# A change to a kernel

A Trainium2 kernel in Tile. Each change is traced through the code before it is run; then its result is given, and at the end why.

## The inputs

From the reference program:

~~~python
D_MODEL = 1024
BATCH = 1
SEQ = 1024
DEPTH = 1
DEC_BATCH = 1
DEC_SEQ = 32
PAST_LEN = 512
CHUNK = 64
N_HEADS = 16
HEAD_DIM = 64
ATTN_WIDTH = N_HEADS * HEAD_DIM
CONV_WIDTH = D_MODEL
CONV_K = 31
CONV_HIST = CONV_K - 1
Q_BLOCK = 128
EPS = 1e-6
OFF_Q = 0
OFF_K = OFF_Q + ATTN_WIDTH
OFF_V = OFF_K + ATTN_WIDTH
OFF_F = OFF_V + ATTN_WIDTH
OFF_GA = OFF_F + N_HEADS
OFF_UA = OFF_GA + ATTN_WIDTH
OFF_UB = OFF_UA + CONV_WIDTH
OFF_GB = OFF_UB + CONV_WIDTH
OFF_MA = OFF_GB + CONV_WIDTH
OFF_MB = OFF_MA + D_MODEL
IN_WIDTH = OFF_MB + D_MODEL
kernel_name = "fox_conformer_gated_hybrid_step"
_drawn_inputs = setup_inputs
def setup_inputs(seed: int = 0) -> dict:
    key = jax.random.key(seed)
    ks = jax.random.split(key, 20)
    nrm = lambda k, shape, scale: jax.random.normal(k, shape, jnp.float32) * scale
    return {
        "x_prompt": nrm(ks[0], (BATCH, SEQ, D_MODEL), 1.0),
        "x_sample": nrm(ks[1], (DEC_BATCH, DEC_SEQ, D_MODEL), 1.0),
        "cache_k": nrm(ks[2], (DEPTH, DEC_BATCH, PAST_LEN, N_HEADS, HEAD_DIM), 1.0),
        "cache_v": nrm(ks[3], (DEPTH, DEC_BATCH, PAST_LEN, N_HEADS, HEAD_DIM), 1.0),
        "cache_logf": jax.nn.log_sigmoid(nrm(ks[4], (DEPTH, DEC_BATCH, PAST_LEN, N_HEADS), 1.0) + 2.5),
        "state_conv": nrm(ks[5], (DEPTH, DEC_BATCH, CONV_HIST, CONV_WIDTH), 0.5),
        "norm_g": 1.0 + nrm(ks[6], (DEPTH, D_MODEL), 0.02),
        "w_in": nrm(ks[7], (DEPTH, D_MODEL, IN_WIDTH), D_MODEL ** -0.5),
        "b_f": jax.random.uniform(ks[8], (DEPTH, N_HEADS), jnp.float32, 1.0, 4.0),
        "q_g": 1.0 + nrm(ks[9], (DEPTH, HEAD_DIM), 0.02),
        "k_g": 1.0 + nrm(ks[10], (DEPTH, HEAD_DIM), 0.02),
        "w_dw": nrm(ks[11], (DEPTH, CONV_K, CONV_WIDTH), CONV_K ** -0.5),
        "b_dw": nrm(ks[12], (DEPTH, CONV_WIDTH), 0.02),
        "ln_g": 1.0 + nrm(ks[13], (DEPTH, CONV_WIDTH), 0.02),
        "ln_b": nrm(ks[14], (DEPTH, CONV_WIDTH), 0.02),
        "w_pa": nrm(ks[15], (DEPTH, ATTN_WIDTH, D_MODEL), ATTN_WIDTH ** -0.5),
        "w_pb": nrm(ks[16], (DEPTH, CONV_WIDTH, D_MODEL), CONV_WIDTH ** -0.5),
        "w_out": nrm(ks[17], (DEPTH, D_MODEL, D_MODEL), D_MODEL ** -0.5),
    }
def setup_inputs(seed=0):
    import zlib
    import numpy as np
    out = dict(_drawn_inputs(seed))
    spreads = {}
    factors = {'cache_logf': 6.42, 'q_g': 8.0, 'b_dw': 7.667, 'ln_g': 8.0, 'ln_b': 8.0}
    for name, (base, spread) in spreads.items():
        noise = np.random.default_rng([zlib.crc32(name.encode()), seed]).standard_normal(out[name].shape)
        drawn = base * np.exp(spread * noise) if base else spread * noise
        out[name] = __import__('jax').numpy.asarray(drawn.astype(out[name].dtype))
    for name, factor in factors.items():
        out[name] = (out[name] * factor).astype(out[name].dtype)
    return out
~~~

## The kernel

This version passes the check below. Parts that the changes do not touch are left out, as marked.

~~~python
from contextlib import ExitStack
import numpy as np
import concourse.bass as bass
import concourse.tile as tile
from concourse import mybir
F32 = mybir.dt.float32
F32R = mybir.dt.float32r
BF16 = mybir.dt.bfloat16
AF = mybir.ActivationFunctionType
ALU = mybir.AluOpType
AX = mybir.AxisListType
D = 1024
T = 1024
TS = 32
TT = T + TS
# ... lines 16 to 18 left out
KT = 8
# ... lines 20 to 24 left out
LNEXP = "natural_log_exp_and_others"
R_U, R_V, R_T, R_S = 0.3, 0.25, 0.3, 0.15
HB = 264
HT = 2 * HB
# ... lines 29 to 32 left out
VC = 260
GROUPS = ("ua", "ub", "ga", "ma", "k", "q", "gb", "mb")
OUTW = ("pb", "pa", "out")
WIDX = {(g, f): i * 8 + f for i, g in enumerate(GROUPS + OUTW) for f in range(8)}
V_NG, V_BDW, V_LNG, V_LNB, V_QG, V_KG, V_WDW, V_BF = 0, 8, 16, 24, 32, 33, 34, 282
# ... lines 38 to 42 left out
def build(tc, xT, xt, wv, wf, ckT, cv, clT, stT, vec, cst, yT, kT, vO, lfO, cpT, csT):
    nc = tc.nc
    es = ExitStack()
    PS = bass.MemoryType.PSUM
    def pool(name, bufs=1, stack=es, **kw):
        return stack.enter_context(tc.tile_pool(name=name, bufs=bufs, reuse_waits="tile", **kw))
# ... lines 49 to 56 left out
    s_g = {g: dram.tile([8, 128, TT], F32, name=f"s_{g}") for g in ("ma", "mb", "ga", "gb")}
# ... lines 58 to 61 left out
    cp = pool("cp")
# ... lines 63 to 65 left out
    rawp = []
    wps = []
    def f32(ap):
        return ap.bitcast(F32)
    def load_raw(key, offset=2000):
        with tc.high_priority(offset=offset):
            rawp.append(rawp.pop(0))
            raw = rawp[-1].tile([128, KT, 128], F32, name="raw", tag="raw", bufs=1)
            nc.sync.dma_start(raw, wf[WIDX[key]])
        return raw
    def split_w(raw, offset=2000):
        with tc.high_priority(offset=offset):
            wh = wps[0].tile([128, KT, 128], F32R, name="wh", tag="wh")
            nc.scalar.copy(wh, raw)
            wl = wps[0].tile([128, KT, 128], F32R, name="wl", tag="wl")
            for k0, k1 in WSP:
                nc.gpsimd.tensor_sub(wl[:, k0:k1, :], raw[:, k0:k1, :], f32(wh[:, k0:k1, :]))
        return wh, wl
    def mms(ps, w, rh, rl, sl, kts=range(KT), first=True, last=True):
        wh, wl = w
        n, N = 0, 3 * len(kts)
        for kt in kts:
            for a, b in ((wh, rh), (wl, rh), (wh, rl)):
                nc.tensor.matmul(ps, a[:, kt, :], b(kt, sl), start=(first and n == 0), stop=(last and n == N - 1))
# ... lines 90 to 93 left out
    chores = []
    pace = {"tick": 0, "n": 0, "rate": 0.0, "credit": 0.0}
    def later(n, fn):
        pace["n"] += 1
        late.append((pace["tick"] + n, pace["n"], fn))
        late.sort(key=lambda e: e[:2])
    def beat():
        pace["tick"] += 1
        while late and late[0][0] <= pace["tick"]:
            late.pop(0)[2]()
        if taps or chores:
            pace["credit"] += pace["rate"]
        while pace["credit"] >= 0 and (taps or chores):
            if chores:
                cost, fn = chores.pop(0)
                fn()
            else:
                cost = taps.pop(0)() or 1.0
            pace["credit"] -= cost
    plan = []
    split = {}
# ... lines 115 to 122 stand in the diff
        for c in range(3):
            ps = pspool.tile([128, CH], F32, name="pj", tag="pj")
            for kt in range(KT):
                mms(ps, w, rh, rl, csl(c), range(kt, kt + 1), kt == 0, kt == KT - 1)
                beat()
                if (c, kt) == (0, 5) and not split:
                    fetch()
                if kt < KT - 1:
                    yield False
            with tc.high_priority(offset=4000):
                evac(c, csl(c), ps)
            yield True
    def proj(*a):
        for _ in steps(*a):
            pass
    xp = pool("xp")
    xh = xp.tile([128, KT, TT], F32R, name="xh", tag="h")
    xl = xp.tile([128, KT, TT], F32R, name="xl", tag="l")
    X = lambda kt, sl: xh[:, kt, sl]
    XL = lambda kt, sl: xl[:, kt, sl]
    pps = ExitStack()
    pq = pool("pq", 1, stack=pps, space=PS)
    pjA = pool("pjA", 4, stack=pps, space=PS)
    class Banks:
        n = 0
        def tile(self, *a, **k):
            self.n += 1
            return (pq if self.n % 5 == 4 else pjA).tile(*a, **k)
    pj = Banks()
    st = pool("st", 2, stack=pps, space=PS)
    tr = pool("tr", 1, stack=pps, space=PS)
    pcv = ExitStack()
    cvp = pool("cvp", 2, stack=pcv, side="right")
    pwp = ExitStack()
    wps.append(pool("wp", 2, stack=pwp, side="right"))
    rawp.append(wps[0])
    us = {}
    taps = []
    pend = []
    def pump(n):
        for _ in range(min(n, len(taps))):
            taps.pop(0)()
    PCS = ((0, T, 0), (T + 30, TS, T))
# ... lines 166 to 172 stand in the diff
                pm = st.tile([128, 512], F32, name="psh", tag="st")
                for a, b in pieces(c * CH, CH):
                    o = slice(b.start - 30, b.stop - 30)
                    nc.tensor.matmul(pm[:, a], ones, y[:, o], start=True, stop=True)
                nc.scalar.mul(shift[:, csl(c)], pm[:, :CH], 1.0 / 128)
        nc.sync.dma_start(s_m, shift)
        sides["shift"] = shift
    def kept(f, y):
        nc.sync.dma_start(s_y[f, :, :T], y[:, :T])
        nc.sync.dma_start(s_y[f, :, T:], y[:, T + 30:])
    def from_shift(f, y):
        shift = sides["shift"]
        for o, n, a in PCS:
            nc.vector.tensor_sub(y[:, o:o + n], y[:, o:o + n], shift[:, a:a + n])
    def into_sums(f, y):
        for o, n, a in PCS:
# ... lines 189 to 202 left out
    def conv_taps(f):
        u = us.pop(f)
        def tap(i):
            w = vec_t[:, V_WDW + f * KC + i:V_WDW + f * KC + i + 1]
            if i == 0:
                y = sides["y", f] = cvp.tile([128, CW], F32, name="y", tag="y")
# ... lines 209 to 216 left out
        taps.extend(items[:4] + pend + items[4:])
# ... lines 218 to 222 left out
    def u_tile(f):
        while f > 1 and ("done", f - 2) not in sides:
            pump(1)
        u = us[f] = cvp.tile([128, UW], F32, name="u", tag="u")
# ... lines 227 to 234 left out
    def u_steps(f, pj):
        u = u_tile(f)
        def ev_ub(c, sl, ps):
            for a, b in pieces(c * CH, CH):
                nc.scalar.copy(u[:, b], ps[:, a])
# ... lines 240 to 245 left out
        for g, ev in (("ub", ev_ub), ("ua", ev_ua)):
            for _ in steps((g, f), X, XL, pj, ev):
                yield
        u_done(f)
    def u_proj(*a, **k):
        for _ in u_steps(*a, **k):
            pass
    xi = ExitStack()
    xip = pool("xip", 1, stack=xi, side="right")
    vec_t = cp.tile([128, NV], F32, name="vec_t")
# ... lines 256 to 261 left out
    order = ExitStack()
    E = mybir.EngineType
    order.enter_context(tc.manual_schedule(engines={E.PE, E.DVE, E.Activation}))
    raws = [xip.tile([128, KT, 128], F32, name="raw0", tag="raw0", bufs=2) for _ in range(2)]
    with tc.high_priority(offset=9000):
# ... lines 267 to 269 left out
        nc.sync.dma_start(raws[0], wf[WIDX["ub", 0]])
        nc.sync.dma_start(vec_t, vec)
        nc.sync.dma_start(raws[1], wf[WIDX["ua", 0]])
# ... lines 273 to 282 left out
    eps_t = cp.tile([128, 1], F32, name="eps_t")
    nc.vector.memset(eps_t, EPS)
    ident = cp.tile([128, 128], F32, name="ident")
    smask = cp.tile([128, TS], F32, name="smask")
    cmask = cp.tile([128, 128], F32, name="cmask")
    bones = cp.tile([128, 128], F32R, name="bones", tag="ob")
    qg8 = cp.tile([128, 1], F32, name="qg8")
    qs_t = cp.tile([128, 8, TS], F32, name="qs_t")
    ks_t = cp.tile([128, 8, TS], F32, name="ks_t")
    os_t = cp.tile([128, 8, TS], F32, name="os_t")
    rs9 = cp.tile([128, 9], F32, name="rs9")
    cq = cp.tile([128, 4], F32, name="cq")
    nc.vector.memset(rs9, 1.0)
    nc.scalar.preload_act_table_set(LNEXP)
# ... lines 297 to 300 left out
    half = slice(0, D // 2), slice(D // 2, D)
    rows = lambda t: min(128, TT - 128 * t)
    def squares(t, act=True, sl=slice(0, D), acc=None):
        r = rows(t)
        acc = rs9[:r, t:t + 1] if acc is None else acc
        sq = xip.tile([128, D], F32, name="sq", tag="sq", bufs=2)[:r, sl]
        x = xtok[t][:r, sl]
        if act:
            nc.scalar.activation(sq, x, AF.Square, accum_out=acc)
        else:
            nc.vector.scalar_tensor_tensor(sq, x, 1.0, x, op0=ALU.mult, op1=ALU.mult, accum_out=acc)
# ... lines 312 to 318 left out
    def scale(t, h, pool=False):
        r = rows(t)
        x, f = xtok[t][:r, half[h]], rs9[:r, t:t + 1]
# ... lines 322 to 326 left out
    def x_split(c, ws, u, jobs):
        o, n = XCH[c]
        sl = slice(o, o + n)
        pss = [pj.tile([128, 512], F32, name="pj", tag="pj") for _ in range(2)]
        def project(kt):
            for w, ps in zip(ws, pss):
                mms(ps[:, :n], w, X, XL, sl, range(kt, kt + 1), kt == 0, kt == KT - 1)
            if kt == KT - 1:
                for a, b in pieces(o, n):
                    nc.scalar.copy(u[:, b], pss[0][:, a])
# ... lines 337 to 342 left out
        for kt in range(KT):
            pt = tr.tile([128, 512], F32, name="ptx", tag="tr") if kt % 3 == 2 else st.tile([128, 512], F32, name="ptx", tag="st")
            for j in range((n + 127) // 128):
                r = min(128, n - 128 * j)
                nc.tensor.transpose(pt[:, 128 * j:128 * j + r],
                                    xtok[o // 128 + j][:r, 128 * kt:128 * kt + 128], ident[:r, :r])
            nc.scalar.mul(xh[:, kt, sl], pt[:, :n], vcol(V_NG, kt))
            nc.vector.scalar_tensor_tensor(xl[:, kt, sl], pt[:, :n], vcol(V_NG, kt), f32(xh[:, kt, sl]),
# ... lines 351 to 353 left out
            behind.append(lambda kt=kt: project(kt))
            if len(behind) > 2:
                behind.pop(0)()
# ... lines 357 to 359 left out
    ws0 = [[xip.tile([128, KT, 128], F32R, name=a, tag=a, bufs=2) for a in ("wh0", "wl0")] for _ in range(2)]
    def high(i, p):
        ks = slice(*WSP[p])
        nc.scalar.copy(ws0[i][0][:, ks, :], raws[i][:, ks, :])
    def low(i, p, eng):
        ks = slice(*WSP[p])
        eng.tensor_sub(ws0[i][1][:, ks, :], raws[i][:, ks, :], f32(ws0[i][0][:, ks, :]))
    part = cp.tile([128, 1], F32, name="part")
    squares(0)
    squares(1, sl=half[0])
    squares(1, False, half[1], part)
    nc.vector.tensor_add(rs9[:, 1:2], rs9[:, 1:2], part)
    step = root(0, 2)
    high(0, 0)
    step()
    scale(0, 0)
    scale(1, 0, True)
    scale(1, 1, True)
    scale(0, 1)
    high(1, 0)
    low(0, 0, nc.vector)
    steps_of = {}
    def rooted(t0, nt):
        steps_of[t0] = root(t0, nt)
    def consts():
        nc.vector.tensor_copy(smask, cst_t[:, C_SM:C_SM + TS])
# ... lines 386 to 392 stand in the diff
        1: [lambda: high(1, 1), lambda: low(1, 1, V), lambda: high(0, 2), lambda: low(0, 2, G)],
        2: [lambda: high(1, 2), lambda: low(1, 2, G), lambda: squares(2)],
        3: [lambda: squares(3), lambda: squares(4, False)],
        4: [lambda: rooted(2, 3)],
        5: [lambda: steps_of[2](), lambda: scale(2, 0), lambda: scale(3, 0, True), lambda: scale(4, 0)],
        6: [lambda: scale(3, 1, True), lambda: scale(2, 1)],
        7: [lambda: scale(4, 1)]})
    x_split(1, ws0, u0, {
        0: [lambda: squares(5), lambda: squares(6, False)],
        1: [lambda: squares(7)],
        2: [lambda: squares(8)],
        3: [lambda: rooted(5, 4)],
        4: [lambda: steps_of[5](), lambda: scale(5, 0), lambda: scale(6, 0, True)],
        5: [lambda: scale(7, 0), lambda: scale(8, 0), lambda: scale(6, 1, True)],
        6: [lambda: scale(5, 1), lambda: scale(7, 1)],
        7: [lambda: scale(8, 1)]})
    x_split(2, ws0, u0, {1: [fetch], 3: [consts], 5: [fetch]})
# ... lines 410 to 417 stand in the diff
    pvw = ExitStack()
    vp = pool("vp", 2, stack=pvw, side="right")
    xsm = vp.tile([128, KT, TS], F32, name="xsm", bufs=1)
    nc.vector.tensor_add(xsm, f32(xh[:, :, T:]), f32(xl[:, :, T:]))
    def split_v(c):
        wh2, wl2, raws2 = [], [], []
        for hf in range(2):
            with tc.high_priority(offset=1500):
                raw = vp.tile([128, 4, VC], F32, name="vraw", tag="vraw", bufs=2)
                nc.sync.dma_start(raw, wv[c, :, hf * 4:hf * 4 + 4, :])
                wh = vp.tile([128, 4, VC], F32R, name="vwh", tag="vwh", bufs=4)
                nc.scalar.copy(wh, raw)
                wl = vp.tile([128, 4, VC], F32R, name="vwl", tag="vwl", bufs=4)
                for k in (0, 2):
                    nc.gpsimd.tensor_sub(wl[:, k:k + 2, :], raw[:, k:k + 2, :], f32(wh[:, k:k + 2, :]))
            wh2.append(wh)
            wl2.append(wl)
            raws2.append(raw)
        def running():
            ps = pj.tile([128, 512], F32, name="pjs", tag="pj")
# ... lines 438 to 441 left out
            pace["credit"] -= 1.3
            later(4, lambda: gathered(ps))
        def gathered(ps):
            v4 = vp.tile([TS, 4, VC], F32, name="v4", tag="v4", bufs=1)
            for j in range(4):
                nc.scalar.copy(v4[:, j, :], ps[32 * j:32 * j + 32, :VC])
            vs = vp.tile([TS, VC], F32, name="vs", tag="vs", bufs=1)
# ... lines 449 to 452 left out
        later(14, running)
        return wh2, wl2
    pace["rate"] = R_U
    u_proj(1, pj)
    for c in range(4):
        if c == 2:
            while ("done", 0) not in sides:
# ... lines 460 to 463 left out
            later(6, shifted)
        pace["rate"] = R_V
        wh2, wl2 = split.pop(("v", c))
        for t in range(8):
            ps = pj.tile([128, 512], F32, name="pjv", tag="pj")
            n = 0
            for kt in range(KT):
                sl = slice(t * 128, t * 128 + 128)
                wh, wl = wh2[kt // 4][:, kt % 4, :], wl2[kt // 4][:, kt % 4, :]
                for a, b in ((xh[:, kt, sl], wh), (xl[:, kt, sl], wh), (xh[:, kt, sl], wl)):
# ... lines 474 to 476 left out
            if t == 2:
                fetch()
            vf = vp.tile([128, 256], F32, name="vf", tag="vf", bufs=6)
            nc.scalar.copy(vf, ps[:, :256])
            vb = vp.tile([128, 4, 128], F32R, name="vb", tag="vb", bufs=5)
            nc.scalar.copy(vb[:, :, 0:64], ps[:, :256].rearrange("p (h d) -> p h d", h=4))
            nc.scalar.copy(z[:, t, 4 * c:4 * c + 4], ps[:, 256:260])
            nc.sync.dma_start(vO[t * 128:t * 128 + 128, 256 * c:256 * c + 256], vf)
            def low(ps=ps, vb=vb, t=t, c=c):
                nc.vector.tensor_sub(vb[:, :, 64:128], ps[:, :256].rearrange("p (h d) -> p h d", h=4),
                                     f32(vb[:, :, 0:64]))
                nc.sync.dma_start(s_v[t, :, 4 * c:4 * c + 4, :], f32(vb))
            later(3, low)
    pvw.close()
    pst = ExitStack()
    pt = pool("pt", 1, stack=pst)
# ... lines 493 to 518 stand in the diff
        if e:
            pairs += [("ub", e, "ua", e)]
        if i == 5:
            pairs += [("gb", 4, "gb", 5)]
    pairs += [("gb", 6, "gb", 7)] + [("ga", f, "ga", f + 1) for f in range(0, 8, 2)]
    NP = len(pairs)
    BP = 56
    LEAD = 22
    W = {}
    S0 = [0]
    def at(t, fn):
        later(t - pace["tick"], fn)
    def raws_of(i):
        if i >= NP:
            return
        g, f, g2, f2 = pairs[i]
        with tc.high_priority(offset=2500):
            w = W[i] = {}
            for a, key in (("a", (g, f)), ("b", (g2, f2))):
                w[a] = pw.tile([128, KT, 128], F32, name="raw" + a, tag="raw" + a, bufs=2)
                nc.sync.dma_start(w[a], wf[WIDX[key]])
            w["a11"], w["a12"] = w["a"][:, 0:4, :], w["a"][:, 4:8, :]
            w["a21"], w["a22"] = w["b"][:, 0:4, :], w["b"][:, 4:8, :]
    def w_sum(i, dst, x, y, own=None):
        w = W[i]
        if own:
            w[dst] = pw.tile([128, 4, 128], F32, name=own, tag=own)
        else:
# ... lines 547 to 553 stand in the diff
            wl = pw.tile([128, 4, 128], F32R, name="swl", tag="swl", bufs=4)
            nc.gpsimd.tensor_sub(wl, raw, f32(wh))
        W[i][k] = wh, wl
    def prepare(i):
        if i >= NP:
            return
        s = S0[0] + i * BP
# ... lines 561 to 571 stand in the diff
    def x_block(k0, s):
        return tuple((lambda kt, c, a=a: a[:, k0 + kt, s.start + c * HB:s.start + c * HB + HB]) for a in (xh, xl))
# ... lines 574 to 613 stand in the diff
        return ap.rearrange("p (c n) -> p c n", c=2)
    def tile_t():
        return ev.tile([128, HT], F32, name="t", tag="t", bufs=3)
    def mul_u(u, half, a, b):
        if half:
            nc.vector.tensor_mul(u[:, 30 + HT:30 + T], a[:, :T - HT], b[:, :T - HT])
            nc.vector.tensor_mul(u[:, 60 + T:60 + T + TS], a[:, T - HT:], b[:, T - HT:])
        else:
            nc.vector.tensor_mul(u[:, 30:30 + HT], a, b)
    class Gates:
        def __init__(self, s, g, f, g2, f2):
            self.rows = (g, f), (g2, f2)
            self.fn = AF.Silu if g[0] == "g" else None
        def block(self, r, half, put):
            t = tile_t()
            put(t)
            g, f = self.rows[r]
            if self.fn is not None:
                nc.scalar.activation(t, t, self.fn)
            nc.sync.dma_start(s_g[g][f, :, HI if half else LO], t)
        def c11(self, b):
            t = tile_t()
            if self.fn is None:
                nc.scalar.copy(two(t), b)
            else:
                nc.scalar.activation(two(t), b, self.fn)
            g, f = self.rows[0]
            nc.sync.dma_start(s_g[g][f, :, LO], t)
    class Inputs:
# ... lines 643 to 645 left out
        def block(self, r, half, put):
            if not half:
                self.u = u = u_tile(self.f)
                put(u[:, 30:30 + HT])
                nc.vector.tensor_mul(u[:, 30:30 + HT], u[:, 30:30 + HT], self.sig)
                return
            t = tile_t()
            put(t)
            if r:
                self.ua = t
                return
            nc.scalar.activation(t, t, AF.Sigmoid)
            def end():
                mul_u(self.u, 1, self.ua, t)
                u_done(self.f)
            later(3, end)
        def c11(self, b):
            self.sig = tile_t()
            nc.scalar.activation(two(self.sig), b, AF.Sigmoid)
    class Keys:
# ... lines 666 to 668 left out
        def tile(self, r):
            if r not in self.n:
                self.n[r] = kqps[0].tile([128, TT], F32, name="qn", tag=f"qn{r}")
            return self.n[r]
        def block(self, r, half, put):
            sl = HI if half else LO
            put(self.tile(r)[:, sl])
            self.norm(r, half)
        def c11(self, b):
            nc.scalar.copy(two(self.tile(0)[:, LO]), b)
            self.norm(0, 0)
        def norm(self, r, half):
            f, qn = self.f, self.tile(r)
            gv, dst, smp = (qg8, s_q, qs_t) if r else (vec_t[:, V_KG:V_KG + 1], s_k, ks_t)
            sl = HI if half else LO
            o = sl.start
            n = T - HT if half else HT
# ... lines 686 to 691 stand in the diff
                nc.scalar.copy(s[1], s[2])
            def low():
                nc.vector.tensor_sub(s[0], s[2], f32(s[1]))
            def root():
                pm = bank()
                for c in range(2):
                    cs = slice(c * HB, c * HB + HB)
                    nc.tensor.matmul(pm[:, c, :HB], bones, s[1][:, cs], start=True, stop=False)
                    nc.tensor.matmul(pm[:, c, :HB], bones, s[0][:, cs], start=False, stop=True)
                s[2] = ri = kqps[0].tile([128, HT], F32, name="sf", tag="sf", bufs=1)
                nc.scalar.activation(two(ri), pm[:, :, :HB], AF.Ln, bias=eps_t, scale=1.0 / HD)
                nc.scalar.activation(ri, ri, AF.Exp, scale=-0.5)
            def scaled():
                nc.vector.scalar_tensor_tensor(qn[:, sl], qn[:, sl], gv, s[2], op0=ALU.mult, op1=ALU.mult)
            def out():
                nc.scalar.copy(s[1][:, :n], qn[:, o:o + n])
                nc.gpsimd.tensor_sub(s[0][:, :n], qn[:, o:o + n], f32(s[1][:, :n]))
                nc.sync.dma_start(dst[0, f * 128:(f + 1) * 128, o:o + n], f32(s[1][:, :n]))
                nc.sync.dma_start(dst[1, f * 128:(f + 1) * 128, o:o + n], f32(s[0][:, :n]))
                if not r:
                    nc.sync.dma_start(kT[f, :, sl], qn[:, sl])
                if half:
                    nc.gpsimd.tensor_scalar(smp[:, f, :], qn[:, T:TT], 1.0, 1.0, op0=ALU.mult, op1=ALU.mult)
            for d, fn in ((0, square), (3, low), (15 if (r, half) == (1, 1) else 22, root), (22 if (r, half) == (1, 1) else 28, scaled), (32, out)):
                at(t0 + d, fn)
    KIND = {"k": Keys, "ub": Inputs}
    def products(i):
        s = S0[0] + i * BP
        assert pace["tick"] == s
        prepare(i + 1)
        at(s + 34, lambda: raws_of(i + 2))
        p = KIND.get(pairs[i][0], Gates)(s, *pairs[i])
        ps = {}
        kept = {}
        def p1_out():
            kept["v"] = ev.tile([128, HT], F32, name="v", tag="v")
            nc.scalar.copy(two(kept["v"]), ps[0])
        def n2_out():
            kept["n"] = ev.tile([128, HT], F32, name="n", tag="n")
            nc.vector.tensor_sub(two(kept["n"]), ps[1], two(kept["v"]))
        def v3_out():
            nc.vector.tensor_add(two(kept["v"]), ps[2], two(kept["n"]))
        def c22(t):
            nc.vector.tensor_sub(two(t), two(kept["v"]), ps[3])
        def c21(t):
            nc.vector.tensor_add(two(t), ps[2], two(kept["n"]))
# ... lines 738 to 746 stand in the diff
                ps[b] = bank("ABCD"[b])[:, :, :HB]
            for c in range(2):
                for kt in range(4):
                    for n, (a, x) in enumerate(((wh, oh), (wl, oh), (wh, ol))):
                        nc.tensor.matmul(ps[b][:, c, :], a[:, kt, :], x(kt, c), start=(first and kt == 0 and n == 0),
                                         stop=(kt == 3 and n == 2), skip_group_check=not first)
                    beat()
        del W[i]
    NZ = 9 * H
    zf = z.rearrange("p a b -> p (a b)")
    def small(name):
        return fps[0].tile([128, NZ], F32, name=name, tag=name)
    def log_sigmoid():
        fps.append(pool("fp", 1, stack=pfp, side="right"))
        lf = fps[0].tile([128, 9, H], F32, name="lf")
        lff = lf.rearrange("p a b -> p (a b)")
        az, ee, s2, ac = small("az"), small("ee"), small("s2"), small("ac")
        V = nc.vector
        ops = [
# ... lines 766 to 771 left out
            lambda: V.tensor_mul(s2, ee, ee),
            lambda: V.tensor_scalar(ac, s2, 1.0 / 17, None, op0=ALU.mult),
        ]
        for m in range(7, 0, -1):
            ops.append(lambda m=m: V.scalar_tensor_tensor(ac, ac, 1.0 / (2 * m + 1), s2, op0=ALU.add, op1=ALU.mult))
# ... lines 777 to 782 left out
        chores.extend([(0.3, op) for op in ops])
        sides["lf"] = lf
    def forget_sums():
        lf = sides["lf"]
        lfT = fps[0].tile([H, TT], F32, name="lfT")
        def turned(c):
            pt = bank()[:, 0, :]
            for t in range(4 * c, min(4 * c + 4, 9)):
                r = 128 if t < 8 else TS
                nc.tensor.transpose(pt[:H, (t % 4) * 128:(t % 4) * 128 + r], lf[:r, t, :], ident[:r, :r])
            w = min(512, TT - c * 512)
            nc.vector.tensor_copy(lfT[:, c * 512:c * 512 + w], pt[:H, :w])
            if c == 2:
                forget_rows(lfT)
        for c in range(3):
            later(8 * c, lambda c=c: turned(c))
    def forget_rows(lfT):
# ... lines 800 to 817 left out
        def out():
            for i in range(2):
                nc.sync.dma_start(s_aq[:, i, :].rearrange("h (a n) -> h a n", n=128),
                                  mn.unsqueeze(1).broadcast_to([H, 8, 128]))
                nc.sync.dma_start(s_ak[:, 2 + i, :], f32(on16))
            for i, rw in enumerate((ch, cl)):
                nc.sync.dma_start(s_aq[:, 2 + i, :], f32(rw))
                nc.sync.dma_start(s_ak[:, i, :], f32(rw))
            for h in range(H):
                nc.sync.dma_start(cq[32 * (h % 4):32 * (h % 4) + 32, h // 4:h // 4 + 1],
                                  s_cs[h, PAST:].rearrange("(n o) -> n o", o=1))
        chores.extend(ops + [(0.0, out)])
    def to_keys():
        while chores:
            chores.pop(0)[1]()
        pfp.close()
        kqps.append(pool("kqp", 1, stack=pkq, side="right"))
    def tables_again():
# ... lines 836 to 841 stand in the diff
                o = half * HT + c * HB
                nc.tensor.matmul(pm[:, c, :], ones_f, acc[:, o:o + HB], start=True, stop=True)
            return pm
        def means(half):
            sl = HI if half else LO
            nc.scalar.mul(two(mean[:, sl]), over_channels(mean, half), 1.0 / D)
        def spread(half):
            sl = HI if half else LO
            t = tile_t()
            nc.scalar.activation(t, mean[:, sl], AF.Square)
            pm = over_channels(rstd, half)
            nc.vector.scalar_tensor_tensor(two(rstd[:, sl]), pm, 1.0 / D, two(t), op0=ALU.mult, op1=ALU.subtract)
            nc.vector.tensor_scalar(rstd[:, sl], rstd[:, sl], EPS, None, op0=ALU.add)
        def root(half):
            sl = HI if half else LO
            v, y, w = rstd[:, sl], tile_t(), tile_t()
            nc.scalar.activation(y, v, AF.Ln)
            nc.scalar.activation(y, y, AF.Exp, scale=-0.5)
            nc.vector.tensor_copy(w, v)
            newton(v, w, y)
            nc.vector.tensor_add(mean[:, sl], mean[:, sl], shift[:, sl])
# ... lines 863 to 872 left out
            hs = slice(64 * h, 64 * h + 64)
            nc.sync.dma_start(f32(QB[0:64]), s_q[1, hs, :])
            nc.sync.dma_start(f32(QB[64:128]), s_q[0, hs, :])
            nc.sync.dma_start(f32(KB[0:64]), s_k[0, hs, :])
            nc.sync.dma_start(f32(KB[64:128]), s_k[1, hs, :])
            nc.sync.dma_start(f32(QA[0:64]), s_q[0, hs, :])
            nc.sync.dma_start(f32(QA[64:68]), s_aq[h])
            nc.sync.dma_start(f32(KA[0:64]), s_k[0, hs, :])
            nc.sync.dma_start(f32(KA[64:68]), s_ak[h])
            if h == 0:
                self.load_v()
        def load_v(self):
            h = self.h
            self.V = self.pool.tile([128, 8, 128], F32R, name="V", tag="V", bufs=1)
            nc.sync.dma_start(f32(self.V), s_v[:, :, h, :].rearrange("b t d -> t b d"))
    p2 = ExitStack()
# ... lines 889 to 903 stand in the diff
        print('taps left', len(taps))
        pump(len(taps))
    lns = s + (NP - 5) * BP
    at(lns + 18, ln_begin)
    for n, d in enumerate((36, 44, 80, 88, 94, 102)):
        at(lns + d, lambda n=n: ln[n]())
    def to_heads():
        pkq.close()
        pcv.close()
        hps.append(pool("hp0", 1, stack=p2, side="right"))
        heads[0].load()
        cps.append(pool("cpl", 2, stack=pcl, side="right"))
    def c_tile(f, t):
        b = {}
        def load():
            b["y"], b["g"] = y, g = [cps[0].tile([128, TT], F32, name=a, tag=a) for a in ("y3", "g3")]
            nc.sync.dma_start(y, s_y[f])
            nc.sync.dma_start(g, s_g["gb"][f])
        def norm():
            nc.vector.tensor_sub(b["y"], b["y"], mean)
            nc.vector.tensor_mul(b["y"], b["y"], rstd)
        def silu():
            nc.scalar.activation(b["y"], b["y"], AF.Silu, bias=vcol(V_LNB, f), scale=vcol(V_LNG, f))
        def out():
            nc.vector.tensor_mul(b["y"], b["y"], b["g"])
            nc.sync.dma_start(s_y[f], b["y"])
        for d, fn in ((0, load), (20, norm), (27, silu), (31, out)):
            at(t + d, fn)
# ... lines 932 to 938 stand in the diff
    while late:
        pace["tick"] += 1
        while late and late[0][0] <= pace["tick"]:
            late.pop(0)[2]()
    assert not taps and not chores
    tables_again()
    order.close()
    pcl.close()
    pst.close()
    es.enter_context(tc.manual_schedule(engines={E.PE}))
    wps[:] = [pool("wpB", 2)]
    rawp[:] = wps
    pq = pool("pq", 1, space=PS)
    sg = pool("sg")
    psS = pool("psS", 2, stack=p2, space=PS)
    psT = pool("psT", 3, stack=p2, space=PS)
    hps.append(pool("hp1", 1, stack=p2, side="right"))
    ap = pool("ap", 2, stack=p2, side="right")
    c_h = xp.tile([128, KT, TT], F32R, name="c_h", tag="h")
    c_l = xp.tile([128, KT, TT], F32R, name="c_l", tag="l")
    def c_half(f):
        c = ap.tile([128, TT], F32, name="c3", tag="c3")
        nc.sync.dma_start(c, s_y[f])
        nc.scalar.copy(c_h[:, f, :], c)
        nc.gpsimd.tensor_sub(c_l[:, f, :], c, f32(c_h[:, f, :]))
    def pb_steps(f):
        def ev(c, sl, ps):
# ... lines 966 to 971 left out
        return steps(("pb", f), lambda kt, sl: c_h[:, kt, sl], lambda kt, sl: c_l[:, kt, sl], pq, ev)
# ... lines 973 to 976 left out
    plan.extend(("pb", f) for f in range(1, 8))
    left = [8 * 24]
    def fill(n, whole=False):
        for _ in range(n):
# ... lines 981 to 983 left out
    class Sample:
# ... lines 985 to 1014 left out
        def turn(self):
# ... lines 1016 to 1020 left out
            pt = psT.tile([128, 512], F32, name="ptr2", tag="T")
            for b in range(4):
                nc.tensor.transpose(pt[:, 128 * b:128 * b + 128], pf[:, 128 * b:128 * b + 128], ident)
            nc.scalar.copy(pts[:, 0:4, :], pt.rearrange("p (b q) -> p b q", b=4))
            pt = psT.tile([128, 512], F32, name="ptr2", tag="T")
            nc.tensor.transpose(pt[:TS, :128], pf[:, PAST:], ident)
            nc.scalar.copy(pts[:TS, 4, :], pt[:TS, :128])
# ... lines 1028 to 1038 left out
    class Block:
# ... lines 1040 to 1064 left out
        def turn(self):
# ... lines 1066 to 1075 left out
            for u in range((i + 4) // 4):
                nj = min(4, i + 1 - 4 * u)
                pt = psT.tile([128, 512], F32, name="ptr2", tag="T")
                for j in range(nj):
                    nc.tensor.transpose(pt[:, 128 * j:128 * j + 128],
                                        P[:, 128 * (4 * u + j):128 * (4 * u + j) + 128], ident)
                p3 = pt[:, :128 * nj].rearrange("p (j q) -> p j q", j=nj)
                js = slice(4 * u, 4 * u + nj)
                nc.scalar.copy(pth[:, js, qo], p3)
                nc.vector.tensor_sub(ptl[:, js, qo], p3, f32(pth[:, js, qo]))
        def values(self):
# ... lines 1087 to 1099 left out
            nc.scalar.copy(ot[own, osl], po[oth, :256])
# ... lines 1101 to 1123 left out
    for n, b in enumerate(seq):
# ... lines 1125 to 1144 left out
    while left[0] > 24:
        fill(1)
    p2.close()
    p3 = ExitStack()
    pj3 = pool("pj3", 7, stack=p3, space=PS)
    pap = pool("pap", 1, stack=p3, side="right")
    ah = pap.tile([128, KT, TT], F32R, name="ah", tag="h")
    al = pap.tile([128, KT, TT], F32R, name="al", tag="l")
    class Banks3:
        n = 0
        def tile(self, *a, **k):
            self.n += 1
            return (pq if self.n % 8 == 0 else pj3).tile(*a, **k)
    pjC = Banks3()
    sg2 = pool("sg2", 4, stack=p3, side="right")
    bg = pool("bg", 5, stack=p3, side="right")
    rawp.extend(pool(f"rw{i}", 1, stack=p3, side="right") for i in range(2))
# ... lines 1162 to 1166 left out
    def a_half(f):
# ... lines 1168 to 1170 left out
        nc.scalar.copy(ah[:, f, :], a)
# ... lines 1172 to 1175 left out
    def outproj(g, rh, rl, mk):
        w = split_w(load_raw((g, 0)))
        pss = [pjC.tile([128, CH], F32, name="pj", tag="pj") for _ in range(3)]
        for kt in range(KT):
            for c in range(3):
                mms(pss[c], w, rh, rl, csl(c), range(kt, kt + 1), kt == 0, kt == KT - 1)
        ev = mk(0)
        with tc.high_priority(offset=4000):
            for c in range(3):
                ev(c, csl(c), pss[c])
        for f in range(1, 8):
            proj((g, f), rh, rl, pjC, mk(f))
    mh = xp.tile([128, KT, TT], F32R, name="mh", tag="h")
    ml = xp.tile([128, KT, TT], F32R, name="ml", tag="l")
    def mk_pa(f):
# ... lines 1191 to 1194 left out
        def ev(c, sl, ps):
            nc.vector.scalar_tensor_tensor(sma[:, sl], sma[:, sl], 1.0, ps, op0=ALU.add, op1=ALU.mult)
            nc.vector.scalar_tensor_tensor(sma[:, sl], yb[:, sl], 1.0, sma[:, sl], op0=ALU.mult, op1=ALU.add)
            nc.scalar.copy(mh[:, f, sl], sma[:, sl])
            nc.gpsimd.tensor_sub(ml[:, f, sl], sma[:, sl], f32(mh[:, f, sl]))
        return ev
    outproj("pa", lambda kt, sl: ah[:, kt, sl], lambda kt, sl: al[:, kt, sl], mk_pa)
    def mk_out(f):
        xres = big("xres")
        nc.sync.dma_start(xres, xT[:, f, :])
        def ev(c, sl, ps):
            nc.vector.scalar_tensor_tensor(xres[:, sl], ps, 0.5, xres[:, sl], op0=ALU.mult, op1=ALU.add)
            nc.sync.dma_start(yT[f, :, sl], xres[:, sl])
        return ev
    outproj("out", lambda kt, sl: mh[:, kt, sl], lambda kt, sl: ml[:, kt, sl], mk_out)
    p3.close()
    es.close()
# ... lines 1212 to 1215 left out
def layouts(x_prompt, x_sample, cache_k, cache_v, cache_logf, state_conv, norm_g, w_in, b_f, q_g, k_g,
# ... lines 1217 to 1222 left out
    W = a["w_in"][0]
    off = {"q": 0, "k": D, "v": 2 * D, "f": 3 * D, "ga": 3 * D + H, "ua": 4 * D + H, "ub": 5 * D + H,
           "gb": 6 * D + H, "ma": 7 * D + H, "mb": 8 * D + H}
    def tiles(w):
        return w.reshape(8, 128, 8, 128).transpose(2, 1, 0, 3)
    ws = [W[:, off[g]:off[g] + D] for g in GROUPS] + [a["w_pb"][0], a["w_pa"][0], a["w_out"][0]]
    wf = c(np.concatenate([tiles(w) for w in ws], axis=0))
    wvv = W[:, off["v"]:off["v"] + D].reshape(8, 128, 4, 256)
    wvf = W[:, off["f"]:off["f"] + H].reshape(8, 128, 4, 4)
# ... lines 1232 to 1253 left out
def unlayout(o):
# ... lines 1255 to 1259 left out
    cp = np.asarray(o["cpT"]).reshape(D, 30).T
    cs = np.asarray(o["csT"]).reshape(D, 30).T
    C = np.ascontiguousarray
    return (C(y[None, :T]), C(y[None, T:]),
            C(k[:T].reshape(1, 1, T, H, HD)), C(v[:T].reshape(1, 1, T, H, HD)), C(lf[:T].reshape(1, 1, T, H)),
            C(cp.reshape(1, 1, 30, D)),
# ... lines 1266 to 1279 left out
~~~

## The check

Each version is built for the chip and then run in the instruction-level simulator with its race detector on. The run must end, and the outputs must be finite and agree with the reference within bounds. A version can fail by a data race, a semaphore race, a deadlock, NaN or inf, wrong values, a read of memory that it has not written, or a refusal by the build. The simulator fills memory that was never written with NaN and refuses most reads of bytes that still belong to an earlier tile. Tile gives a tile its slot at its first write; tiles of one tag take their slots in the order in which the code first writes them, while other ready work may be reordered; a deadlock over slots is found when the kernel is built. The race detector takes semaphore waits and drains, with what follows from them, as order. Queue order serves between TensorE's matmuls and transposes, except in the row-tile case below; on another engine it does not order a compute instruction's write after an earlier compute instruction's read, whatever the distance. It also counts as data races, when nothing orders them, two engines on one PSUM bank and 32-partition quadrant, reads included; two matmuls from different row tiles of one tiling mode into one bank and quadrant; and two Pool instructions in which different Q7 cores both read or both write the same 16 partitions, the cores being counted from each operand's start partition. A wait on an engine's compute instruction covers its earlier compute instructions. Most reads of SBUF or PSUM bytes last written under another tensor's name are refused, padding included.

## Change 1, to the kernel above

~~~diff
--- before.py
+++ after.py
@@ -115,8 +115,6 @@
     def fetch():
         if plan:
             key = plan.pop(0)
-            if not plan:
-                rawp[:] = wps
             split[key] = split_v(key[1]) if key[0] == "v" else split_w(load_raw(key))
     def steps(key, rh, rl, pspool, evac):
         w = split.pop(key) if key in split else split_w(load_raw(key))
@@ -166,7 +164,7 @@
     sides = {}
     def shift_of(y):
         shift = cvp.tile([128, TT], F32, name="shift", bufs=1)
-        ones = cvp.tile([128, 128], F32, name="ones", bufs=1)
+        ones = vp.tile([128, 128], F32, name="ones", bufs=1)
         nc.gpsimd.memset(ones, 1.0)
         with tc.high_priority(offset=3000):
             for c in range(3):
@@ -386,7 +384,7 @@
         nc.vector.tensor_copy(cmask, cst_t[:, C_CM:C_CM + 128])
         nc.vector.tensor_copy(bones, cst_t[:, C_BO:C_BO + 128])
         nc.vector.tensor_scalar(qg8, vec_t[:, V_QG:V_QG + 1], 0.125, None, op0=ALU.mult)
-    plan.extend([("ub", 1), ("ua", 1)] + [("v", c) for c in range(4)] + [("ub", 2), ("ua", 2)])
+    plan.extend([("ub", 1), ("ua", 1)] + [("v", c) for c in range(4)] + [("ub", 2), ("ua", 2), ("ub", 3), ("ua", 3)])
     V, G = nc.vector, nc.gpsimd
     x_split(0, ws0, u0, {
         0: [lambda: low(1, 0, V), lambda: high(0, 1), lambda: low(0, 1, G)],
@@ -410,8 +408,6 @@
     for b in behind:
         b()
     xi.close()
-    prw = ExitStack()
-    rawp.extend(pool(f"rx{i}", 1, stack=prw, side="right") for i in range(2))
     u_done(0)
     z = cp.tile([128, 9, H], F32, name="z")
     nc.vector.memset(z, 0.0)
@@ -493,26 +489,33 @@
     pw = pool("pw", 1, stack=pst)
     ptm = ExitStack()
     tm = pool("tm", 1, stack=ptm, side="right")
-    t2 = [pt.tile([128, 4, HT], F32R, name=f"t2{a}") for a in "hl"]
-    t3 = [pt.tile([128, 4, HT], F32R, name=f"t3{a}") for a in "hl"]
+    t2, t3, t4 = [[pt.tile([128, 4, HT], F32R, name=n + a) for a in "hl"] for n in ("t2", "t3", "t4")]
     t1f = tm.tile([128, 4, HT], F32, name="t1f")
     LO, HI = slice(0, HT), slice(HT, TT)
-    def parts(dst, j, t, eng=None):
+    def parts(dst, j, t):
         nc.scalar.copy(dst[0][:, j, :], t)
-        (eng or nc.vector).tensor_sub(dst[1][:, j, :], t, f32(dst[0][:, j, :]))
+        nc.vector.tensor_sub(dst[1][:, j, :], t, f32(dst[0][:, j, :]))
     def t_build(j):
-        b11, b12, b22 = [tm.tile([128, HT], F32, name=a, tag=a, bufs=2) for a in ("b11", "b12", "b22")]
-        for b, k in ((b12, j), (b22, 4 + j)):
-            nc.gpsimd.tensor_add(b, f32(xh[:, k, HI]), f32(xl[:, k, HI]))
+        b11, b12, b22 = [tm.tile([128, HT], F32, name=a, tag=a) for a in ("b11", "b12", "b22")]
         t1 = t1f[:, j, :]
-        chores[:0] = [
-            (0.4, lambda: nc.vector.tensor_add(b11, f32(xh[:, j, LO]), f32(xl[:, j, LO]))),
-            (0.4, lambda: nc.vector.tensor_sub(t1, b11, b12)),
-            (0.4, lambda: nc.vector.tensor_sub(b12, b12, b22)),
-            (0.4, lambda: (parts(t3, j, b12), nc.vector.tensor_add(b22, b22, t1))),
-            (0.4, lambda: parts(t2, j, b22)),
-        ]
-    pairs = [("gb", 0, "gb", 1), ("ub", 3, "ua", 3), ("gb", 2, "gb", 3)]
+        def joined(b, k, s):
+            nc.gpsimd.tensor_add(b, f32(xh[:, k, s]), f32(xl[:, k, s]))
+        joined(b12, j, HI)
+        joined(b22, 4 + j, HI)
+        def lows():
+            joined(b11, 4 + j, LO)
+            nc.vector.tensor_sub(t3[1][:, j, :], b12, f32(t3[0][:, j, :]))
+        return [lambda: nc.vector.tensor_add(b11, f32(xh[:, j, LO]), f32(xl[:, j, LO])),
+                lambda: nc.vector.tensor_sub(t1, b11, b12),
+                lambda: (nc.vector.tensor_sub(b12, b12, b22), nc.scalar.copy(t3[0][:, j, :], b12)),
+                lambda: (nc.vector.tensor_add(b22, b22, t1), nc.scalar.copy(t2[0][:, j, :], b22)),
+                lows,
+                lambda: nc.vector.tensor_sub(t2[1][:, j, :], b22, f32(t2[0][:, j, :])),
+                lambda: (nc.vector.tensor_sub(b11, b11, b22), parts(t4, j, b11))]
+    def t_next(j):
+        if j < 4:
+            chores[:0] = [(0.6, fn) for fn in t_build(j)] + [(0.0, lambda: t_next(j + 1))]
+    pairs = [("gb", 0, "gb", 1), ("gb", 2, "gb", 3)]
     for i, e in enumerate((4, 5, 0, 6, 0, 7, 0, 0)):
         m = "ma" if i < 4 else "mb"
         pairs += [("k", i, "q", i), (m, 2 * i % 8, m, 2 * i % 8 + 1)]
@@ -547,7 +550,7 @@
             w[dst] = w[y]
         nc.vector.tensor_add(w[dst], w[x], w[y])
     def w_split(i, k):
-        raw = W[i][prods(i)[k][0]]
+        raw = W[i][PROD[k][0]]
         with tc.high_priority(offset=2000):
             wh = pw.tile([128, 4, 128], F32R, name="swh", tag="swh", bufs=4)
             nc.scalar.copy(wh, raw)
@@ -561,11 +564,9 @@
         at(s - 30, lambda: w_sum(i, "s1", "a21", "a22", "s1"))
         at(s - 27, lambda: w_sum(i, "s2", "s1", "a11", "s2"))
         at(s - 24, lambda: w_sum(i, "s3", "a11", "a21"))
-        at(s + (23 if i else 16), lambda: w_sum(i, "s4", "s2", "a12"))
+        at(s + 23, lambda: w_sum(i, "s4", "s2", "a12"))
         for k in range(7):
             at(s + 8 * k - LEAD, lambda k=k: w_split(i, k))
-    def prods(i):
-        return PROD if i else PROD[:5] + (PROD[6], PROD[5])
     PROD = (("a11", "b11", 0, True, True), ("s2", "t2", 1, True, True), ("s3", "t3", 2, True, True),
             ("s1", "t1", 3, True, True), ("a12", "b21", 0, False, True), ("a22", "t4", 2, False, True),
             ("s4", "b22", 3, False, True))
@@ -574,40 +575,27 @@
     OPS = {"b11": x_block(0, LO), "t1": x_block(0, HI), "b21": x_block(4, LO), "b22": x_block(4, HI)}
     def t_op(name, t):
         OPS[name] = tuple((lambda kt, c, a=a: a[:, kt, c * HB:c * HB + HB]) for a in t)
-    t_op("t2", t2)
-    t_op("t3", t3)
-    raws_of(0)
-    raws_of(1)
-    S0[0] = pace["tick"] + 6 * KT
+    for n, t in (("t2", t2), ("t3", t3), ("t4", t4)):
+        t_op(n, t)
+    S0[0] = pace["tick"] + 12 * KT
+    at(S0[0] - 60, lambda: (raws_of(0), raws_of(1)))
     prepare(0)
-    for j in range(4):
-        chores.append((0.0, lambda j=j: t_build(j)))
+    t_next(0)
     pace["rate"] = R_T
-    u_proj(2, pj)
-    assert pace["tick"] == S0[0]
-    while chores:
-        chores.pop(0)[1]()
+    for f in (2, 3):
+        u_proj(f, pj)
+    assert pace["tick"] == S0[0] and not chores
     t1 = (xh[:, 0:4, HI], xl[:, 0:4, HI])
     for j in range(4):
         parts(t1, j, t1f[:, j, :])
     ptm.close()
-    prw.close()
     pwp.close()
     pps.close()
-    pt4 = pool("pt4", 1, stack=pst)
     ev = pool("ev", 1, stack=pst)
     psW = pool("psW", 1, stack=pst, space=PS)
-    t4 = [pt4.tile([128, 4, HT], F32R, name=f"t4{a}") for a in "hl"]
-    t_op("t4", t4)
     pfp = ExitStack()
     pkq = ExitStack()
     fps, kqps = [], []
-    def t4_build(j):
-        b, c = [ev.tile([128, HT], F32, name="t", tag="t", bufs=3) for _ in range(2)]
-        nc.vector.tensor_add(b, f32(xh[:, 4 + j, LO]), f32(xl[:, 4 + j, LO]))
-        nc.vector.tensor_add(c, f32(t2[0][:, j, :]), f32(t2[1][:, j, :]))
-        nc.vector.tensor_sub(b, b, c)
-        parts(t4, j, b)
     def bank(tag="B"):
         return psW.tile([128, 2, 512], F32, name="ps" + tag, tag=tag)
     def two(ap):
@@ -686,6 +674,8 @@
             t0 = self.s + {(1, 1): 36, (0, 0): 62, (1, 0): 72, (0, 1): 82}[r, half]
             s = []
             def square():
+                if r and half:
+                    nc.scalar.preload_act_table_set(LNEXP)
                 s.extend(kqps[0].tile([128, HT], F32R, name=a, tag=a, bufs=3) for a in ("sa", "sb"))
                 s.append(kqps[0].tile([128, HT], F32, name="sf", tag="sf", bufs=1))
                 nc.scalar.activation(s[2], qn[:, sl], AF.Square)
@@ -738,9 +728,9 @@
         def c12(t):
             nc.vector.tensor_sub(two(t), ps[3], two(kept["n"]))
         for t, fn in ((9, p1_out), (18, n2_out), (26, v3_out), (34, lambda: p.block(1, 1, c22)),
-                      (42, lambda: p.c11(ps[0])), (50 if i else 58, lambda: p.block(1, 0, c21)), (58 if i else 50, lambda: p.block(0, 1, c12))):
+                      (42, lambda: p.c11(ps[0])), (50, lambda: p.block(1, 0, c21)), (58, lambda: p.block(0, 1, c12))):
             at(s + t, fn)
-        for k, (wn, xn, b, first, last) in enumerate(prods(i)):
+        for k, (wn, xn, b, first, last) in enumerate(PROD):
             wh, wl = W[i].pop(k)
             oh, ol = OPS[xn]
             if first:
@@ -836,6 +826,8 @@
         sides["tables"] = nc.scalar.preload_act_table_set("exp_and_others")
     def layernorm():
         shift = sides["shift"]
+        ones_f = cp.tile([128, 128], F32, name="ones_f", tag="ob")
+        nc.vector.memset(ones_f, 1.0)
         def over_channels(acc, half):
             pm = bank()[:, :, :HB]
             for c in range(2):
@@ -889,15 +881,11 @@
     pcl = ExitStack()
     hps, cps = [], []
     heads = [Head(h) for h in range(H)]
-    ones_f = cvp.tile([128, 128], F32, name="ones_f", tag="ones", bufs=1)
-    pace["rate"] = 0.0
-    for j in range(4):
-        later(4 + 7 * j, lambda j=j: t4_build(j))
     s = S0[0]
-    at(s + 32, lambda: pace.update(rate=R_S, credit=0.0))
-    at(s + 36, log_sigmoid)
-    at(s + BP + 36, forget_sums)
-    at(s + 3 * BP + 26, to_keys)
+    pace["rate"] = R_S
+    at(s + 2, log_sigmoid)
+    at(s + BP + 24, forget_sums)
+    at(s + 2 * BP + 26, to_keys)
     def ln_begin():
         taps.extend(pend)
         pend.clear()
@@ -932,7 +920,6 @@
     at(lns + 106, to_heads)
     for f in range(8):
         c_tile(f, lns + 108 + 20 * f)
-    nc.vector.memset(ones_f, 1.0)
     ln = layernorm()
     for i in range(NP):
         products(i)
~~~

### Trace

1. The hunks, in order.
 - `fetch`: `rawp[:] = wps` at plan end is gone.
 - `shift_of`: `ones` moves from `cvp` to `vp`.
 - `plan` gains ("ub",3),("ua",3).
 - The `prw` pools rx0 and rx1 go.
 - `t4` joins `t2`/`t3` in `pt`; `b11/b12/b22` go to one slot each; `t_build` returns seven chores chained by `t_next`; `pairs` loses ub/ua 3.
 - `prods(i)` becomes `PROD`; s4 always comes at s+23.
 - `S0` becomes tick + 12*KT, with two `u_proj` calls before it; `pt4` and `t4_build` go.
 - `square` gains a table preload; `p.block` timings become fixed.
 - `ones_f` becomes a `cp` tile with tag "ob", allocated and memset inside `layernorm()`; the `cvp` tile and its separate memset go.
 - `log_sigmoid`, `forget_sums` and `to_keys` are moved in time.

2. Raw staging. `rawp` now holds only `wps[0]`, so `rawp.append(rawp.pop(0))` rotates a list of one. Can the single "raw" slot lock? `split_w` reads raw by `nc.scalar.copy(wh, raw)` and the `tensor_sub` calls, all written before the next `load_raw`. The next DMA waits for those reads, and none of them needs the next DMA. `wh`/`wl` have two slots each: one set is in use by `steps`, the other is fetched at (0,5) when `split` is empty. No cycle here.

3. `ones` in `vp`. Is `vp` open when `shift_of` runs? The printed `later(6, shifted)` stands in the v loop at c == 2, and `pvw.close()` comes after c == 3. The memset on Pool writes the tile under its own name before the matmuls read it. It closes on that order.

4. Tick count. One `steps` is 3 * 8 = 24 beats and a `u_proj` runs two, giving 48. Two of them give 96 = 12*KT, so the tick assertion holds. Chores: 4 * 7 * 0.6 = 16.8 of credit at `R_T` = 0.3 per beat is about 56 beats, below 96, and `beat` takes chores before taps. Each `t_next` entry costs 0.0 and puts the next group in front. The `not chores` half holds too, starting credit aside.

5. T operands. First trip, j=0: Pool writes b12 from k=0 HI and b22 from k=4 HI. DVE writes b11, then t1 = b11-b12, b12 -= b22, b22 += t1. `lows` calls `joined(b11, 4+j, LO)`, which overwrites b11 after t1 has read it, then writes the t3 low part from b12. Finally b11 - b22 gives t4. At that point b22 holds t2's value, as the old `t4_build` formed from t2's high and low parts. j=3 is the same with k=3 and 7. With one slot per tag, j=1's first write of b12 waits for j=0's readers, all written earlier in the code. The values agree and there is no cycle. All reads of `xh` HI precede `parts(t1, ...)`, which writes that region, and Tile tracks the overlap.

6. Space. `pt` holds six tiles of 4*528*4 = 8448 bytes, 50688 in all; `tm` holds 8448 + 3*2112 = 14784. Together 65472, against 33792 + 21120 + 8192 = 63104 before. Growth is 2368 bytes. The total cannot be formed, since parts of `cp` and `cvp` are left out.

7. Products. `raws_of(0)` and `raws_of(1)` run at s-60, `w_sum` from s-30, `w_split(0, 0)` at s-22. Each reads W after it is filled. With `PROD` for i=0, t4 is product 5 on bank C and is ready before S0. s4 at s+23 precedes its split at s+48-22 = s+26. Output order: bank C's t4 product ends at 48 and c21 is emitted at s+50; bank D's at 56, c12 at s+58. Consistent.

8. Forget and keys. `log_sigmoid` at s+2 to `forget_sums` at s+80 is 78 beats at 0.15 = 11.7 of credit, about 39 ops of 0.3. The printed part of `ops` is well below that. The first k pair is now index 2, and its first `block(1,1)` is at s+2*BP+34, after `to_keys` at s+2*BP+26. The pool exists in time.

9. The tag "ob". `pool("cp")` has bufs=1. `bones = cp.tile([128, 128], F32R, name="bones", tag="ob")` is first written in `consts` at x_split(2). The new lines are `ones_f = cp.tile([128, 128], F32, name="ones_f", tag="ob")` and `nc.vector.memset(ones_f, 1.0)`, in the body of `layernorm`. Is the memset held back until lns+18? No: `ln = layernorm()` runs directly before `for i in range(NP): products(i)`; only the returned closures are timed by `at`. So the memset precedes every key root in program order.

10. Who still reads `bones` then? `root` in `Keys.norm`: `nc.tensor.matmul(pm[:, c, :HB], bones, s[1][:, cs], ...)`. Its first trip is in product 2, about s+2*BP+36+15; later trips follow through k7, all written after the memset. The one "ob" slot is free only when all readers of `bones` are done, so the memset waits for the last of these matmuls.

11. Can the memset slip behind them? The code stands in `tc.manual_schedule(engines={E.PE, E.DVE, E.Activation})`, so DVE keeps code order; the Trainium skill's PSUM page gives VectorE a strict FIFO queue. The matmul on `s[0]` needs `low`, a DVE `tensor_sub(s[0], s[2], ...)` written after the memset. `qn` also comes through DVE, by `c22`. So: the memset waits for `bones`' release, the release for the root matmuls, and those for DVE work behind the memset. That is a closed cycle. Even without the queue, the key phase would have to finish first. Before the change, `ones_f` took tag "ones", whose earlier tile `ones` had its last read in `shift_of`, so nothing later held the slot.

12. Remaining place: the preload in `square` only switches the activation table set to one the root's `Ln` and `Exp` use. It adds no memory access.

13. Weighing. The arithmetic, ticks and operand builds hold. The slot cycle on "ob" is certain on every schedule that keeps DVE order, and it is met when the build allocates slots. A space refusal is only possible, with 2368 bytes of growth. The forecast is a deadlock over the "ob" slot, between `memset(ones_f)` and the later `bones` matmuls.

Verdict before the run: it deadlocks (chance of passing: 4 in 100).

### Result

The version deadlocked.

~~~text
DeadlockException: Deadlock detected!
Tile u_3889 (needed by I-3890, InstMemset from kernel.py::225) is waiting for a slot of tag 'u' (without tag= or offset=, a tile's tag is its name) of pool 'cvp' (bufs=2); all of that tag's slots are held by u_2088, u_2332.
Tile rawa_2733 (needed by I-2734, InstDMACopy from kernel.py::542) is waiting for a slot of tag 'rawa' (without tag= or offset=, a tile's tag is its name) of pool 'pw' (bufs=2); all of that tag's slots are held by rawa_2267, rawa_2271.
Tile rawb_2735 (needed by I-2736, InstDMACopy from kernel.py::542) is waiting for a slot of tag 'rawb' (without tag= or offset=, a tile's tag is its name) of pool 'pw' (bufs=2); all of that tag's slots are held by rawb_2269, rawb_2273.
Tile ones_f_2571 (needed by I-2572, InstMemset from kernel.py::830) is waiting for a slot of tag 'ob' of pool 'cp' (bufs=1); all of that tag's slots are held by bones_189.
If the tiles on a line above must be live at the same time, raise bufs= for their tag or give some of them another tag.
  line 1263, in kernel: with tile.TileContext(nc, schedule_with_timeline_sim=True) as tc:
~~~

## Trying a fix

Steps 9 to 11 of the trace found this. The message's `ones_f_2571`, needed by the `memset` I-2572, waits for the one "ob" slot held by `bones_189`; the lines for `u_3889`, `rawa_2733` and `rawb_2735` name tiles whose holders need DVE work behind that `memset`.

~~~diff
--- before.py
+++ after.py
@@ -827,11 +827,13 @@
     def layernorm():
         shift = sides["shift"]
-        ones_f = cp.tile([128, 128], F32, name="ones_f", tag="ob")
-        nc.vector.memset(ones_f, 1.0)
+        def ones_made():
+            sides["ones_f"] = cp.tile([128, 128], F32, name="ones_f", tag="ob")
+            nc.vector.memset(sides["ones_f"], 1.0)
+        at(lns + 18, ones_made)
         def over_channels(acc, half):
             pm = bank()[:, :, :HB]
             for c in range(2):
                 o = half * HT + c * HB
-                nc.tensor.matmul(pm[:, c, :], ones_f, acc[:, o:o + HB], start=True, stop=True)
+                nc.tensor.matmul(pm[:, c, :], sides["ones_f"], acc[:, o:o + HB], start=True, stop=True)
             return pm
         def means(half):
~~~

With 28 pairs, `lns` is s+23*BP, and the last key pair is index 21. Its last `root` comes at 21*56+82+22, which is lns-8, so all printed `bones` readers precede the `memset` at lns+18. The first `means` follows at lns+36. The tile keeps its "ob" slot and adds no bytes. Remaining risks are a left-out later reader of `bones`, and another fault that the deadlock hid. Chance of passing: 77 in 100.

The patched version passed the check.

The pass confirms that the "ob" cycle is gone and that no second fault hid behind it; it settles nothing about the chip. The patch cures the fault and keeps the shared slot: only the tile's creation and its `memset` move, to lns+18. The cause's clause on `rawb_2735` is inference. The late printed reader of pair 0's held `rawb` tile is the split of "a22", a Scalar copy and a Pool subtraction. The clause on `u_3889` rests on left-out tap lines. That the closure called at lns+36 is the first `means` rests on the left-out end of `layernorm`.

## Why change 1 failed

The deciding rule is the one given under the check: tiles of one tag take the slot at their first write, in code order, and the message confirms the wait. With bufs=1 the later tile's first write waits for every reader of the earlier one, those written after it included, and so for all that those readers wait for. Here that includes the DVE `low` subtractions, which the manual schedule keeps behind the `memset`. Before the change no other printed tile had the tag "ob", so in the printed code the late readers of `bones` held nothing back.

On a chip. The build stops while the instructions are being ordered, so no program exists and nothing reaches a chip.

The trace in hindsight. The forecast was right. Steps 9 to 11 decided it.

Step 6 is false in "Growth is 2368 bytes". Its sum leaves out `ones`, 128 * 4 = 512 bytes, which left `cvp` and is gone with `vp` by then; the growth in that phase is 1856.

Step 5 is false as worded in "All reads of `xh` HI precede `parts(t1, ...)`". The products read `xh` HI afterwards through the operands "t1" and "b22". What holds is that every read that needs the old values of blocks 0 to 3 comes first; "t1" is meant to read the new ones, and "b22" reads blocks 4 to 7, which `parts` does not write.

Step 3 rests on the left-out body that calls `shift_of`, and step 8 on `ops` lines that are not printed. The patched version keeps those hunks and passes, which settles for this check the doubts over space, over `ones` in `vp` and over the chore timing.

To carry over. When a change gives a tile the tag of another in a pool with bufs=1, find where its first write stands in code order, not where its users are timed, and check that every reader of the earlier tile comes before it or needs no work that is kept behind it.
